# A change to a kernel

A Trainium2 kernel in raw Bass. Each change is traced through the code before it is run; then its result is given, and at the end why.

## The inputs

From the reference program:

~~~python
D_MODEL = 1024
BATCH = 1
SEQ = 256
DEPTH = 2
DEC_BATCH = 8
DEC_SEQ = 4
PAST_LEN = 1024
PAGE_SIZE = 128
N_A_LAYERS = DEPTH // 2
N_B_LAYERS = DEPTH - N_A_LAYERS
N_DENSE = (DEPTH + 1) // 2
N_MOE = DEPTH // 2
A_HEADS = 8
A_DQK = D_MODEL // (2 * A_HEADS)
A_DV = D_MODEL // A_HEADS
A_CHUNK = 64
GATE_CAP = 15.0
A_PROJ = A_HEADS * (2 * A_DQK + 2 * A_DV + 2)
B_HEADS = 8
Q_LORA = 384
KV_LORA = 256
NOPE_DIM = 128
ROPE_DIM = 64
B_DV = 128
ROPE_THETA = 10000.0
Q_BLOCK = 128
SOFTMAX_SCALE = (NOPE_DIM + ROPE_DIM) ** -0.5
D_FF = 2752
N_EXPERTS = 8
TOP_K = 2
D_FF_EXPERT = 3584
EPS = 1e-6
kernel_name = "yoco_mlstm_mla_moe_step"
~~~

The reference program's inputs, by name, type and shape:

~~~text
x_prompt: float32 [1, 256, 1024]
x_sample: float32 [8, 4, 1024]
state_C: float32 [1, 8, 8, 64, 128]
state_n: float32 [1, 8, 8, 64]
state_m: float32 [1, 8, 8]
cache_ckv: float32 [80, 128, 256]
cache_krope: float32 [80, 128, 64]
page_table: int32 [8, 8]
g_norm_a: float32 [1, 1024]
w_in_a: float32 [1, 1024, 3088]
b_gate_a: float32 [1, 16]
g_head_a: float32 [1, 8, 128]
w_out_a: float32 [1, 1024, 1024]
g_kv: float32 [1024]
w_dkv: float32 [1024, 320]
g_ckv: float32 [256]
w_uk: float32 [256, 8, 128]
w_uv: float32 [256, 8, 128]
g_norm_b: float32 [1, 1024]
w_dq: float32 [1, 1024, 384]
g_q: float32 [1, 384]
w_uq: float32 [1, 384, 1536]
w_o_b: float32 [1, 1024, 1024]
g_ffn_d: float32 [1, 1024]
w_gate_d: float32 [1, 1024, 2752]
w_up_d: float32 [1, 1024, 2752]
w_down_d: float32 [1, 2752, 1024]
g_ffn_m: float32 [1, 1024]
w_router: float32 [1, 1024, 8]
w_gate_m: float32 [1, 8, 1024, 3584]
w_up_m: float32 [1, 8, 1024, 3584]
w_down_m: float32 [1, 8, 3584, 1024]
g_final: float32 [1024]
~~~

## The kernel

This version passes the check below. Parts that the changes do not touch are left out, as marked.

~~~python
from contextlib import ExitStack
import concourse.bass as bass
from concourse import mybir
F32 = mybir.dt.float32
I32 = mybir.dt.int32
U32 = mybir.dt.uint32
F32R = mybir.dt.float32r
P = 128
D = 1024
DC = D // P
TP = 256
NB, NS = 8, 4
TS = NB * NS
T = TP + TS
TOK = [(0, P, 0), (P, P, 1), (TP, TS, 2)]
H = 8
HP = H // 2
# ... lines 18 to 21 left out
CT = CKV // P
# ... lines 23 to 28 left out
BUFS = 3
FF = 2752
FT = (FF + P - 1) // P
FLAST = FF - (FT - 1) * P
E = 8
FE = 3584
CW = 512
CE = FE // CW
KD = CW // P
SLOTS = 7
SLOTW = DC * CW
ARENA = 18368
HALFW = SLOTW // 2
HALVES = 7
STAGES = 3
ORDER = [("gate", 0), ("up", 0)] + [(kind, j + (kind != "down")) for j in range(CE - 1) for kind in ("gate", "up", "down")]
# ... lines 45 to 70 left out
def build(nc, i, out):
# ... lines 72 to 74 left out
    with ExitStack() as ctx:
# ... lines 76 to 80 left out
        with nc.sbuf_tensor("ring", [P, SLOTS, SLOTW], F32) as ring:
            pass
        mring = sb("mring", [P, HALVES, HALFW])
        sb("gap", [P, 4 * SLOTW - HALVES * HALFW])
        wpart = sb("wpart", [P, STAGES, 2, HALFW], F32R)
        xT = sb("xT", [P, DC, T])
        xn = sb("xn", [P, DC, T])
        cs = sb("cs", [P, CCOLS])
        gT = sb("gT", [P, GROWS])
        wg = sb("wg", [P, DC, 2 * H])
        cols = sb("cols", [P, 16])
        tiny = sb("tiny", [H, 32])
        ints = sb("ints", [1, 8], I32)
# ... lines 94 to 99 stand in the diff
        bank = [ctx.enter_context(nc.psum_tensor(f"bank{n}", [P, 512], F32)) for n in range(5)]
        wide = ctx.enter_context(nc.psum_tensor("wide", [P, 3 * 512], F32))
        bank += [wide[:, 512 * n:512 * (n + 1)] for n in range(3)]
        def c(name, rows=P):
# ... lines 104 to 110 left out
        def area(at, *dims, rows=P):
            n = 1
            for d in dims:
                n *= d
            v = arena[0:rows, at:at + n]
            if len(dims) == 2:
                return v.rearrange("p (a b) -> p a b", a=dims[0])
            if len(dims) == 3:
                return v.rearrange("p (a b d) -> p a b d", a=dims[0], b=dims[1])
            return v
# ... lines 121 to 136 left out
        uT = area(17496, 3, 2 * H)
        eI, eC = area(17544, HP, TS), area(17672, HP * NB)
        xflat = xn[:, :, :].rearrange("p a b -> p (a b)")
        qbd = xflat[:, 0:HP * 288].rearrange("p (j n) -> p j n", j=HP)
# ... lines 141 to 148 stand in the diff
        qrope = area(4608, H, TP, rows=ROPE)
        qrs = area(4608 + H * TP, NB, H * NS, rows=ROPE)
        ckvT, krT = area(6912, CT, T), area(7488, T, rows=ROPE)
        ctok = area(7776, 3, CKV + ROPE)
# ... lines 153 to 191 left out
        names = """ld_const ld_x ld_gain ld_tiny ld_wg ld_state ld_ac ld_pages ld_wr ld_gf
            gt_full gt_ready bg_ready x_full x_ready sq_ready ss_full std_ready xn_ready
            ga_full ga_free gd_full gd_free gates_full lf_ready rows_ready uT_full uT_ready e_ready
            qe_ready inter_full inter_tok inter_ready s_full D_made exp_done W_made nd_full em_done h_made kd_made
            st_full st_free hsq_ready hss_full hstd_ready y_ready stored
            ckv_raw ckv_ready kr_ready cq_raw cq_ready ss2_full std2_ready sq2_ready
# ... lines 198 to 204 stand in the diff
        cr_full = [sem(f"cr_full{k}") for k in range(BUFS)]
        w_full = [sem(f"w_full{k}") for k in range(SLOTS)]
        half_full = [sem(f"half_full{k}") for k in range(HALVES)]
        w_in, w_out = i["w_in_a"][0], i["w_out_a"][0]
# ... lines 209 to 211 left out
        def chunk(name, w, c0, n):
            k = w.shape[0] // P
            chunks.append((name, [(k, n, 0, P, rows_of(w, c0, n))]))
# ... lines 215 to 223 left out
        FCH = [(n * CW, min(CW, FF - n * CW)) for n in range((FF + CW - 1) // CW)]
        for n, (a, w) in enumerate(FCH):
            chunk(f"gd{n}", i["w_gate_d"][0], a, w)
            chunk(f"ud{n}", i["w_up_d"][0], a, w)
        wd = i["w_down_d"][0]
        for m in range(DC):
            chunks.append((f"dd{m}", [
                (FT - 1, P, 0, P, wd[0:(FT - 1) * P, m * P:(m + 1) * P].rearrange("(c p) n -> p c n", p=P)),
                (1, P, (FT - 1) * P, FLAST, wd[(FT - 1) * P:FF, m * P:(m + 1) * P].rearrange("(c p) n -> p c n", c=1)),
            ]))
        chunk("dkv", i["w_dkv"], 0, CKV + ROPE)
        chunk("dq", i["w_dq"][0], 0, QL)
        chunk("uk", i["w_uk"].rearrange("c h n -> c (h n)"), 0, H * NOPE)
        for n in range(2):
            chunk(f"uq{n}", i["w_uq"][0], n * HP * (NOPE + ROPE), HP * (NOPE + ROPE))
        chunk("uv", i["w_uv"].rearrange("c h n -> c (h n)"), 0, hv)
        for n in range(2):
# ... lines 241 to 253 stand in the diff
            return (h + 2) % HALVES
        def loaded(it, h):
            return (half_full[place(h % IH)], it * (16 * IH // HALVES) + 16 * (h // HALVES + 1))
        def stage(h):
            return h % STAGES
        def turn_at(j):
            return 2 * ORDER.index(("gate", j + 1)) + 1 if j < CE - 1 else 2 * ORDER.index(("down", j - 1)) + 1
        def after(kind, j):
            return STAGES + 2 * (ORDER.index((kind, j)) + 1)
        block = ctx.enter_context(nc.Block())
        @block.tensor
# ... lines 265 to 271 stand in the diff
                n_ga[0] += 1
                return bank[(n_ga[0] - 1) % 2]
            def out_d():
                if n_gd[0] >= 2:
                    pe.wait_ge(S["gd_free"], n_gd[0] - 1)
                n_gd[0] += 1
                return bank[2 + (n_gd[0] - 1) % 2]
            def done_a(ins, last_of=None):
                ins.then_inc(S["ga_full"], 1)
                if last_of:
                    release[CH[last_of]] = (S["ga_full"], n_ga[0])
            def done_d(ins, last_of=None):
                ins.then_inc(S["gd_full"], 1)
                if last_of:
                    release[CH[last_of]] = (S["gd_full"], n_gd[0])
            def product(o, pairs):
# ... lines 288 to 293 stand in the diff
                for m in range(chunks_):
                    pe.wait_ge(S["sq_ready"], first + m + 1)
                    ins = pe.matmul(bank[7][:, 0:T], ones, sq[:, m, :], start=(m == 0), stop=(m == chunks_ - 1))
                ins.then_inc(S["ss_full"], 1)
# ... lines 298 to 312 left out
            for m in range(HP):
                o = out_d()
                for k in range(DC):
                    if m == 0:
                        pe.wait_ge(S["xn_ready"], k + 1)
# ... lines 318 to 322 left out
            product(bank[5][0:H, 0:T], [(wg[:, k, H:2 * H], xn[:, k, :]) for k in range(DC)]).then_inc(S["gates_full"], 1)
# ... lines 324 to 361 left out
            pe.wait_ge(S["ga_free"], n_ga[0])
# ... lines 363 to 375 left out
            pe.wait_ge(S["gd_free"], n_gd[0])
# ... lines 377 to 389 left out
            def attend(h):
                if h:
                    pe.wait_ge(S["h_made"], h)
                pe.matmul(bank[4][:, 0:T], ident[0:H, h:h + 1].to_broadcast([H, P]), rA, start=True,
                          stop=True).then_inc(S["m_full"], 1)
# ... lines 395 to 438 left out
            for m in range(DC):
                name = f"out{m // 4}"
                arrived(name)
                w = wview(name, DC, CW)
                o = out_d()
                for k in range(DC):
                    if m == 0:
                        pe.wait_ge(S["y_ready"], k + 1)
# ... lines 447 to 479 stand in the diff
            pe.wait_ge(S["xn_ready"], 3 * DC)
            for m in range(CT + 1):
                rows = P if m < CT else ROPE
                o = out_d()
                ins = product(o[0:rows, 0:T], [(w[:, k, m * P:m * P + rows], hn[:, k, :]) for k in range(DC)])
                done_d(ins, "dkv" if m == CT else None)
            pe.wait_ge(S["xn_ready"], 4 * DC)
            arrived("dq")
            w = wview("dq", DC, QL)
            pe.wait_ge(S["gd_free"], GD_CQ)
# ... lines 490 to 525 left out
            def latent_q(h):
                pe.wait_ge(S["ga_free"], ga_q + 2 * (h + 1))
# ... lines 528 to 540 left out
            pe.wait_ge(S["gd_free"], n_gd[0])
# ... lines 542 to 572 left out
            def cache_transposes(b):
                pe.wait_ge(ck_full[b % BUFS], 16 * NPG * (b // BUFS + 1))
                for g in range(6):
# ... lines 576 to 580 left out
                    part, half = g // 2, g % 2
                    for pg in range(4):
                        page = half * 4 + pg
                        src = ctk[b % BUFS][:, page, part * P:(part + 1) * P] if part < CT else crk[b % BUFS][:, page, :]
# ... lines 585 to 644 left out
            for m in range(DC):
# ... lines 646 to 649 left out
                for k in range(DC):
                    if m == 0:
                        pe.wait_ge(S["gd_free"], heads_out - DC + k + 1)
# ... lines 653 to 655 left out
            pe.wait_ge(S["xn_ready"], 5 * DC)
# ... lines 657 to 667 left out
            pe.wait_ge(S["gd_free"], n_gd[0])
# ... lines 669 to 676 left out
            def gather(half):
# ... lines 678 to 682 left out
                ins.then_inc(S["misc_full"], 1)
            pe.wait_ge(S["p_made"], 1)
            gather(0)
            gather(1)
            pe.wait_ge(S["tables_ready"], 1)
            n_items = pe.value_load(ints[0:1, 0:1], min_val=E, max_val=ITEMS)
            with pe.Fori(0, n_items) as it:
# ... lines 690 to 699 stand in the diff
                    else:
                        pe.wait_ge(S["misc_free"], it * (SHARED - 1) + (max(1, use) if use <= 10 else use - 1))
                def rows(kind, j, o):
                    for half in range(2):
                        w = parts(2 * ORDER.index((kind, j)) + half, DC // 2)
                        for q in range(DC // 2):
                            m = half * DC // 2 + q
                            ins = split_product(o, [x[:, m, :] for x in xg], [p[:, q, :] for p in w], m == 0, m == DC - 1)
                        ins.then_inc(S["used"], 1)
                def gate(j):
                    pe.wait_ge(S["gu_done"], it * CE + 1 + max(0, j - 1))
# ... lines 711 to 713 left out
                def turn(j):
                    pe.wait_ge(S["gu_done"], it * CE + 1 + j + 1)
# ... lines 716 to 718 left out
                    ins.then_inc(S["misc_full"], 1)
                def down(j):
                    pe.wait_ge(S["misc_free"], it * (SHARED - 1) + j + 3)
                    if j == 0:
                        pe.wait_ge(S["y_free"], it + 1)
                    for half in range(2):
# ... lines 725 to 732 left out
                        ins.then_inc(S["used"], 1)
                pe.wait_ge(S["xg_ready"], it + 1)
# ... lines 735 to 739 left out
                ins.then_inc(S["misc_full"], 1)
# ... lines 741 to 752 left out
                pe.wait_ge(S["y_free"], it + 2)
                for u, (t0, tn, tt) in enumerate(TOK):
                    for half in range(2):
                        n = 1 + CE + 2 + 2 * u + half
                        free(n)
                        pe.matmul(bank[6 + n % 2][0:tn, :], PTg[:, t0:t0 + tn], ysb[:, half * CW:(half + 1) * CW],
                                  start=True, stop=True).then_inc(S["misc_full"], 1)
        @block.vector
        def _(v):
            chain = [0]
            def link(ins):
# ... lines 764 to 769 stand in the diff
                v.wait_ge(S["gd_full"], n_gd[0])
                return bank[2 + (n_gd[0] - 1) % 2]
            def free_d(ins):
                ins.then_inc(S["gd_free"], 1)
            def normalise(k, chunks_, src, gname, dst, ready, first=True, every=True):
                if first:
                    v.wait_ge(S["std_ready"], k + 1)
                    link(v.reciprocal(stdv(k), stdv(k)))
                for m in range(chunks_):
                    ins = v.scalar_tensor_tensor(out=dst[:, m, :], in0=src[:, m, :], scalar=gain(gname, m),
                                                 in1=stdv(k), op0=ALU.mult, op1=ALU.mult)
                    if every or m == chunks_ - 1:
# ... lines 782 to 785 left out
            v.tensor_scalar(tiny[:, 2:4], tiny[:, 0:2], 1.0 / CAP, None, ALU.mult).then_inc(S["bg_ready"], 1)
            for m in range(DC):
                v.wait_ge(S["x_full"], m + 1)
                v.tensor_copy(xT[:, m, :], bank[m % 2][:, 0:T]).then_inc(S["x_ready"], 1)
# ... lines 790 to 798 left out
            m0 = tiny[:, 8:16]
# ... lines 800 to 823 left out
            v.tensor_scalar(rM, rM, -1.0, None, ALU.mult).then_inc(S["rows_ready"], 1)
# ... lines 825 to 833 left out
            v.wait_ge(S["ga_free"], HP)
            link(v.memset(xflat[:, 0:HP * 288], 0.0))
            v.tensor_tensor(qdiag, qT[:, :, TP:T].rearrange("p j (b s) -> p j b s", s=NS),
                            eI[:, :, :].rearrange("p j (b s) -> p j b s", s=NS), ALU.mult).then_inc(S["qe_ready"], 1)
# ... lines 838 to 865 left out
            for h in range(H):
# ... lines 867 to 873 left out
                v.tensor_tensor(Wt[0:TS, TP + P:WM], Dh[h % 2][0:TS, TP + P:WM], s[0:TS, TP + P:WM],
                                ALU.mult).then_inc(S["W_made"], 1)
# ... lines 876 to 884 left out
                v.tensor_tensor(xn[:, h, TP:T], inN[:, h, :], den[:, TP:T], ALU.mult).then_inc(S["h_made"], 1)
# ... lines 886 to 891 left out
            def mask_keys(b):
                v.tensor_scalar(kmb[b % 2], Ke[0:TS, 2, :], c("bsel", TS)[:, b:b + 1], None, ALU.mult).then_inc(S["kd_made"], 1)
            v.wait_ge(S["gd_free"], n_gd[0])
            mask_keys(0)
            mask_keys(1)
            for b in range(NB):
                for g in range(2):
# ... lines 899 to 901 left out
                    for jj in range(2):
                        j = 2 * g + jj
                        ins = v.scalar_tensor_tensor(out=Ce[:, j, b, :], in0=Ce[:, j, b, :],
                                                     scalar=eC[:, j * NB + b:j * NB + b + 1],
                                                     in1=o[:, jj * 129:jj * 129 + 129], op0=ALU.mult, op1=ALU.add)
# ... lines 907 to 909 left out
            for h in range(H):
                v.wait_ge(S["hstd_ready"], h + 1)
                link(v.reciprocal(den, bank[4 + h % 2][:, 0:T]))
                link(v.scalar_tensor_tensor(out=xn[:, h, :], in0=xn[:, h, :], scalar=gain("g_head_a", h), in1=den,
                                            op0=ALU.mult, op1=ALU.mult))
                v.tensor_tensor(oT[:, h, :], oT[:, h, :], xn[:, h, :], ALU.mult).then_inc(S["y_ready"], 1)
            def residual():
                for m in range(DC):
                    o = in_d()
                    free_d(v.tensor_tensor(xT[:, m, :], xT[:, m, :], o[:, 0:T], ALU.add))
# ... lines 920 to 931 stand in the diff
                o = in_d()
                free_d(v.tensor_copy(raw[:, m, :], o[:, 0:T]))
            o = in_d()
            free_d(v.tensor_copy(rtmp[0], o[0:ROPE, 0:T]))
            def rotate(n, src):
                v.wait_ge(S["rot_full"], n)
                v.tensor_tensor(rt2, bank[4][0:ROPE, 0:T], c("sin", ROPE), ALU.mult)
                link(v.tensor_tensor(src, src, c("cos", ROPE), ALU.mult))
            rotate(1, rtmp[0])
            v.tensor_tensor(krT, rtmp[0], rt2, ALU.add).then_inc(S["kr_ready"], 1)
            normalise(3, CT, raw, "g_ckv", ckvT, "ckv_ready", every=False)
            for m in range(QT):
                o = in_d()
# ... lines 945 to 954 left out
            for h in range(H):
# ... lines 956 to 958 left out
                v.tensor_tensor(qrs[:, :, h * NS:(h + 1) * NS], rt_[:, TP:T].rearrange("p (b s) -> p b s", s=NS),
                                rt2[:, TP:T].rearrange("p (b s) -> p b s", s=NS), ALU.add).then_inc(S["qr_ready"], 1)
# ... lines 961 to 965 left out
            def softmax_max(n, s, rows, mask_at, mask):
# ... lines 967 to 971 left out
                v.tensor_scalar(nb, mx, -SCALE, None, ALU.mult).then_inc(S["max_ready"], 1)
# ... lines 973 to 983 left out
            for u, (h, q) in enumerate(units):
                keys = (q + 1) * P
                p = prob2[u % 2][:, 0:keys]
                v.tensor_scalar(p, p, reciprocal_sum(u, P), None, ALU.mult).then_inc(S["p_ready"], 1)
# ... lines 988 to 995 left out
            def cache_evac(b):
                for g in (1, 3, 5):
                    n = 6 * b + g
                    v.wait_ge(S["tp_full"], n + 1)
                    part, half = g // 2, g % 2
# ... lines 1001 to 1010 left out
            for b in range(NB):
# ... lines 1012 to 1024 left out
                v.tensor_scalar(osb, bank[3][0:TS, 0:CKV], rs, None, ALU.mult).then_inc(S["os_ready"], 1)
# ... lines 1026 to 1049 left out
            v.tensor_tensor(mk, mk, mc("valid").unsqueeze(2).to_broadcast([P, 3, E]), ALU.mult).then_inc(S["mask_ready"], 1)
            v.tensor_tensor(gk[:, :, 1:2], top[:, :, 1:2], top[:, :, 0:1], ALU.subtract).then_inc(S["mask_ready"], 1)
            v.wait_ge(S["gk_exp"], 1)
# ... lines 1053 to 1077 left out
            link(v.tensor_scalar(nf[:, 0:1], cum[:, 2 * E - 1:2 * E], float(E), None, ALU.add))
            link(v.tensor_tensor(cum, cum, fl, ALU.subtract))
            for j in range(EXTRA):
                link(v.scalar_tensor_tensor(out=sel, in0=cum, scalar=float(j), in1=fl, op0=ALU.is_equal, op1=ALU.mult))
                link(v.tensor_tensor(s16, sel, mc("eidx"), ALU.mult))
                link(v.reduce_sum(nf[:, 1 + j:2 + j], s16, AX.X))
                link(v.tensor_tensor(s16, sel, mc("kbase"), ALU.mult))
                link(v.reduce_sum(nf[:, 6:7], s16, AX.X))
                for src, dst in ((pos, posI), (gt, gateI)):
                    link(v.tensor_tensor(p48.rearrange("p a (e k) -> p a e k", k=2),
                                         src.unsqueeze(3).to_broadcast([P, 3, E, 2]),
                                         sel.rearrange("p (e k) -> p e k", k=2).unsqueeze(1).to_broadcast([P, 3, E, 2]), ALU.mult))
                    link(v.reduce_sum(dst[:, :, E + j:E + j + 1], p48, AX.X))
                link(v.tensor_scalar(posI[:, :, E + j], posI[:, :, E + j], nf[:, 6:7], None, ALU.subtract))
# ... lines 1092 to 1099 stand in the diff
                low(xgp[:, 1, cut], bank[6 + half][:, :], xgp[:, 0, cut]).then_inc(S[("misc_free", "xg_ready")[half]], 1)
            def split(it, h):
                v.wait_ge(S["hi_ready"], it * IH + h + 1)
                low(wpart[:, stage(h), 1, :], mring[:, place(h % IH), :], wpart[:, stage(h), 0, :]).then_inc(S["lo_ready"], 1)
            take_tokens(0, 1)
            take_tokens(1, 2)
            v.memset(cols[0:1, 12:13], 0.0).then_inc(S["gu_done"], 1)
            v.memset(cols[0:1, 15:16], 0.0).then_inc(S["used"], STAGES)
            v.memset(cols[0:1, 13:14], 0.0).then_inc(S["y_free"], 1)
            for h in range(STAGES):
                split(0, h)
            with v.Fori(0, n_items) as it:
                base = it * SHARED + 2
                for h in range(STAGES, IH + STAGES):
                    split(it, h)
                    for j in range(CE):
                        first = 2 * ORDER.index(("up", j))
                        if h == first + 3:
                            v.wait_ge(S["silu_done"], it * CE + j + 1)
                            v.wait_ge(S["used"], it * IH + after("up", j))
                            v.tensor_tensor(hh[j % 2], sl[j % 2], bank[2 + j % 2][:, :], ALU.mult).then_inc(S["gu_done"], 1)
                        if h == turn_at(j) + 2:
                            v.wait_ge(S["hh_hi"], it * CE + j + 1)
                            low(hhp[:, j % 2, 1, :], bank[6 + (1 + j) % 2][:, :], hhp[:, j % 2, 0, :]).then_inc(S["misc_free"], 1)
                    if h == 6:
                        v.wait_ge(S["misc_full"], base + 1)
                        v.tensor_copy(PTg, bank[6][:, 0:T]).then_inc(S["misc_free"], 1)
# ... lines 1127 to 1129 left out
                    if h == IH:
                        v.wait_ge(S["used"], it * IH + after("down", CE - 1))
                        v.tensor_copy(ysb[:, 0:CW], bank[4][:, :])
                        v.tensor_copy(ysb[:, CW:D], bank[5][:, :]).then_inc(S["y_free"], 1)
                    if h == IH + 1:
                        take_tokens(1, it * 2 + 4)
                for u, (t0, tn, tt) in enumerate(TOK):
                    for half in range(2):
                        n = 1 + CE + 2 + 2 * u + half
                        v.wait_ge(S["misc_full"], base + n + 1)
                        a = acc[0:tn, tt, half * CW:(half + 1) * CW]
                        v.tensor_tensor(a, a, bank[6 + n % 2][0:tn, :], ALU.add).then_inc(S["misc_free"], 1)
            v.memset(cols[0:1, 14:15], 0.0).then_inc(S["acc_done"], 1)
            for t0, tn, tt in TOK:
                v.wait_ge(S["fin_ss"], tt + 1)
                s = cols[0:tn, 8 + tt:9 + tt]
                link(v.reciprocal(s, s))
                v.scalar_tensor_tensor(out=acc[0:tn, tt, :], in0=acc[0:tn, tt, :], scalar=s, in1=gfin[0:tn, :],
                                       op0=ALU.mult, op1=ALU.mult).then_inc(S["fin_ready"], 1)
        @block.scalar
        def _(a):
# ... lines 1151 to 1157 left out
                n_link[0] += 1
                ins.then_inc(S["achain"], 1)
                a.wait_ge(S["achain"], n_link[0])
            def in_a():
# ... lines 1162 to 1169 stand in the diff
                a.wait_ge(S["ss_full"], k + 1)
                a.activation(stdv(k), bank[7][:, 0:T], ACT.Sqrt, bias=c("eps"), scale=1.0 / width).then_inc(S["std_ready"], 1)
            a.wait_ge(S["ld_const"], 16)
            squares(DC, xT, xn, "x_ready", 0)
# ... lines 1174 to 1180 left out
            for m in range(HP):
                o = in_a()
                a.activation(qT[:, m, :], o[:, 0:T], ACT.Copy, scale=DK ** -0.5).then_inc(S["ga_free"], 1)
            for m in range(DC):
                o = in_a()
                a.activation(oT[:, m, :], o[:, 0:T], ACT.Sigmoid).then_inc(S["ga_free"], 1)
# ... lines 1187 to 1191 left out
            for h in range(H):
                a.wait_ge(S["D_made"], h + 1)
                a.activation(Dh[h % 2], Dh[h % 2], ACT.Exp).then_inc(S["exp_done"], 1)
                a.wait_ge(S["m_full"], h + 1)
                a.activation(bank[4][:, 0:T], bank[4][:, 0:T], ACT.Exp).then_inc(S["em_done"], 1)
            a.wait_ge(S["h_made"], H)
            def head_square(h):
                if h >= 2:
                    a.wait_ge(S["hss_full"], h - 1)
                a.activation(Dh[h % 2][:, 0:T], xn[:, h, :], ACT.Square).then_inc(S["hsq_ready"], 1)
            head_square(0)
            for h in range(H):
                if h + 1 < H:
                    head_square(h + 1)
                a.wait_ge(S["hss_full"], h + 1)
                b4 = bank[4 + h % 2][:, 0:T]
# ... lines 1208 to 1220 stand in the diff
            squares(QT, raw, cq, "gd_free", GD_CQ)
            root(4, QL)
            a.wait_ge(S["kr_ready"], 1)
            a.wait_ge(S["cq_ready"], 1)
            for h in range(H):
                if h >= 2:
                    a.wait_ge(S["qr_ready"], h - 1)
                    a.wait_ge(S["gd_full"], GD_QL + CT * (h - 1))
                o = in_a()
                a.activation(qn[h % 2], o[:, 0:T], ACT.Copy).then_inc(S["ga_free"], 1)
                o = in_a()
                a.activation(rtmp[h % 2], o[0:ROPE, 0:T], ACT.Copy).then_inc(S["ga_free"], 1)
# ... lines 1233 to 1240 left out
            def cache_evac(b):
                for g in (0, 2, 4):
                    a.wait_ge(S["tp_full"], 6 * b + g + 1)
                    part, half = g // 2, g % 2
# ... lines 1245 to 1256 left out
            squares(DC, xT, acc_sq, "gd_free", GD_MOE - DC)
            root(5, D)
            a.wait_ge(S["mask_ready"], 2)
            a.activation(gk[:, :, 1:2], gk[:, :, 1:2], ACT.Exp).then_inc(S["gk_exp"], 1)
            a.wait_ge(S["tables_ready"], 1)
            n_items = a.value_load(ints[0:1, 0:1], min_val=E, max_val=ITEMS)
            def take_tokens(half, full, count):
                a.wait_ge(S["misc_full"], full)
                a.activation(xgp[:, 0, half * CW:(half + 1) * CW], bank[6 + half][:, :], ACT.Copy).then_inc(S["xg_hi"], 1)
            def split(it, h):
                a.wait_ge(*loaded(it, h))
                a.wait_ge(S["used"], it * IH + h + 1)
                a.activation(wpart[:, stage(h), 0, :], mring[:, place(h % IH), :], ACT.Copy).then_inc(S["hi_ready"], 1)
# ... lines 1270 to 1277 stand in the diff
            with a.Fori(0, n_items) as it:
                for h in range(STAGES, IH + STAGES):
                    split(it, h)
                    for j in range(CE):
                        first = 2 * ORDER.index(("gate", j))
                        if h == first + 3:
                            a.wait_ge(S["used"], it * IH + after("gate", j))
                            a.wait_ge(S["gu_done"], it * CE + 1 + max(0, j - 1))
                            a.activation(sl[j % 2], bank[j % 2][:, :], ACT.Silu).then_inc(S["silu_done"], 1)
                        if h == turn_at(j) + 2:
                            a.wait_ge(S["misc_full"], it * SHARED + 2 + 1 + j + 1)
                            a.activation(hhp[:, j % 2, 0, :], bank[6 + (1 + j) % 2][:, :], ACT.Copy).then_inc(S["hh_hi"], 1)
# ... lines 1290 to 1293 left out
            a.wait_ge(S["acc_done"], 1)
            for t0, tn, tt in TOK:
                s = cols[0:tn, 8 + tt:9 + tt]
                link(a.activation(xtk[0:tn, tt, :], acc[0:tn, tt, :], ACT.Square, accum_out=s))
                a.activation(s, s, ACT.Sqrt, bias=c("eps", tn), scale=1.0 / D).then_inc(S["fin_ss"], 1)
        @block.gpsimd
        def _(g):
# ... lines 1301 to 1309 left out
            g.dma_start(out[2][0, 0].rearrange("h k v -> k h v"), Cp[:, :, 0:DV]).then_inc(S["stored"], 16)
            g.dma_start(out[3][0, 0].rearrange("h k -> k h"), Cp[:, :, DV]).then_inc(S["stored"], 16)
            g.dma_start(out[4][0].rearrange("a h -> h a"), tiny[:, 16:17]).then_inc(S["stored"], 16)
            g.dma_start(out[9][0].rearrange("b h -> h b"), tiny[:, 17:17 + NB]).then_inc(S["stored"], 16)
            g.wait_ge(S["st_free"], HP + 2 * NB)
            for h in range(H):
                r, j = (h % 2) * DK, h // 2
                g.dma_start(out[7][0][:, h].rearrange("b k v -> k b v"), Ce[r:r + DK, j, :, 0:DV]).then_inc(S["stored"], 16)
                g.dma_start(out[8][0][:, h].rearrange("b k -> k b"), Ce[r:r + DK, j, :, DV]).then_inc(S["stored"], 16)
            def load_rotary(b):
                with g.Fori(0, NPG) as j:
                    page = g.value_load(pages[0:1, bass.ds(j + b * NPG, 1)], min_val=0, max_val=i["cache_krope"].shape[0] - 1)
# ... lines 1322 to 1328 stand in the diff
            g.wait_ge(S["gd_free"], GD_QL)
            for n, (dst_c, dst_r) in enumerate(((out[5][0], out[6][0]), (out[10], out[11]))):
                for dst, a0, a1 in ((dst_c, 0, CKV), (dst_r, CKV, CKV + ROPE)):
                    if n == 0:
                        g.dma_start(dst.rearrange("(t p) c -> p t c", p=P), ctok[:, 0:2, a0:a1]).then_inc(S["kv_stored"], 16)
                    else:
                        g.dma_start(dst.rearrange("b s c -> (b s) c"), ctok[0:TS, 2, a0:a1]).then_inc(S["kv_stored"], 16)
            for b in range(2, NB):
                if b == 2:
                    g.wait_ge(*release[CH["uq1"]])
# ... lines 1339 to 1345 left out
            g.wait_ge(S["kv_stored"], 64)
        @block.sync
        def _(sp):
            sp.dma_start(xtok[:, 0, :], i["x_prompt"][0, 0:P, :]).then_inc(S["ld_x"], 16)
            sp.dma_start(xtok[:, 1, :], i["x_prompt"][0, P:TP, :]).then_inc(S["ld_x"], 16)
            sp.dma_start(xtok[0:TS, 2, :], i["x_sample"].rearrange("b s d -> (b s) d")).then_inc(S["ld_x"], 16)
            sp.dma_start(cs[:, :], i["const"]).then_inc(S["ld_const"], 16)
            for name, rows in GAINS:
                src = i[name][0] if len(i[name].shape) > 1 else i[name]
                if len(src.shape) == 1:
                    src = src.rearrange("(r n) -> r n", n=P)
                sp.dma_start(Dh[0][G0[name]:G0[name] + rows, 0:P], src).then_inc(S["ld_gain"], 16)
            def load_cache(b):
                with sp.Fori(0, NPG) as j:
                    page = sp.value_load(pages[0:1, bass.ds(j + b * NPG, 1)], min_val=0, max_val=i["cache_ckv"].shape[0] - 1)
                    sp.dma_start(ctk[b % BUFS][:, bass.ds(j, 1), :],
# ... lines 1362 to 1376 stand in the diff
                if kind != "down":
                    src = w[bass.ds(e, 1), half * D // 2:(half + 1) * D // 2, j * CW:(j + 1) * CW]
                else:
                    src = w[bass.ds(e, 1), j * CW + half * CW // 2:j * CW + (half + 1) * CW // 2, :]
                sp.dma_start(mring[:, place(h), :].rearrange("p (c n) -> p c n", c=a),
                             src.rearrange("e (c p) n -> p (e c) n", p=P)).then_inc(half_full[place(h)], 16)
            def item_rest(it, e):
                h0 = 2 * ORDER.index(("down", 0))
                for h in range(HALVES, IH):
                    if h != h0:
                        sp.wait_ge(S["lo_ready"], it * IH + h - HALVES + 1)
                        expert_half(e, h)
                    if h == h0 + 1:
                        expert_half(e, h0)
            def item_first(it, e, halves=range(HALVES)):
# ... lines 1392 to 1398 stand in the diff
                        if b == 2:
                            sp.wait_ge(*release[CH["uq1"]])
                        else:
                            sp.wait_ge(S["av_full"], b - BUFS + 1)
                        load_cache(b)
                sp.wait_ge(*release[under[h]])
                expert_half(0, h)
            with sp.Fori(0, E - 1) as it:
# ... lines 1407 to 1409 left out
            def expert(number):
                return sp.value_load(ints[0:1, number], min_val=0, max_val=E - 1)
            sp.wait_ge(S["tables_ready"], 1)
# ... lines 1413 to 1420 left out
            for t0, tn, tt in TOK:
                sp.wait_ge(S["fin_ready"], tt + 1)
                dst = out[0][0, t0:t0 + tn, :] if tt < 2 else out[1].rearrange("b s d -> (b s) d")
                sp.dma_start(dst, acc[0:tn, tt, :]).then_inc(S["outs"], 16)
            sp.wait_ge(S["outs"], 48)
            sp.wait_ge(S["stored"], 16 * STORES_A)
GA_FFN = HP + DC
GD_FFN = HP + 6 + 3 + DC
GD_CKV = GD_FFN + FT + DC
# ... lines 1430 to 1432 left out
STORES_A = 4 + 2 * H
def shape_constants():
# ... lines 1435 to 1438 left out
    parts = {
# ... lines 1440 to 1454 left out
        parts[name] = np.concatenate([tab, tab, np.zeros((P - ROPE, T))])
# ... lines 1456 to 1491 left out
~~~

## The check

Each version is built for the chip and then run in the instruction-level simulator with its race detector on. The run must end, and the outputs must be finite and agree with the reference within bounds. A version can fail by a data race, a semaphore race, a deadlock, NaN or inf, wrong values, a read of memory that it has not written, or a refusal by the build. The simulator fills memory that was never written with NaN and refuses most reads of bytes that still belong to an earlier tile. The race detector takes semaphore waits and drains, with what follows from them, as order. Queue order serves between TensorE's matmuls and transposes, except in the row-tile case below; on another engine it does not order a compute instruction's write after an earlier compute instruction's read, whatever the distance. It also counts as data races, when nothing orders them, two engines on one PSUM bank and 32-partition quadrant, reads included; two matmuls from different row tiles of one tiling mode into one bank and quadrant; and two Pool instructions in which different Q7 cores both read or both write the same 16 partitions, the cores being counted from each operand's start partition. A wait on an engine's compute instruction covers its earlier compute instructions. Most reads of SBUF or PSUM bytes last written under another tensor's name are refused, padding included.

## Change 1, to the kernel above

~~~diff
--- before.py
+++ after.py
@@ -94,6 +94,8 @@
         pages = sb("pages", [1, NB * NPG], I32)
         with nc.sbuf_tensor("arena", [P, ARENA], F32) as arena:
             pass
+        with nc.sbuf_tensor("ffparts", [P, 2 * (FT + DC) * T], F32R) as ffparts:
+            pass
         sb("below", [P, ARENA - 2 * D - 4 * CW])
         xgp = sb("xgp", [P, 2, D], F32R)
         hhp = sb("hhp", [P, 2, 2, CW], F32R)
@@ -141,8 +143,9 @@
         qdiag = xflat[:, 0:HP * 288].rearrange("p (j b s) -> p j b s", j=HP, s=TS + NS)[:, :, 0:NB, 0:NS]
         itok = xflat[0:TS, HP * 288:HP * 288 + H * (DV + 1)].rearrange("p (h n) -> p h n", h=H)
         den = area(17832, T)
-        hT = area(0, FT, T)
-        sg = [area(6336, T), area(6624, T)]
+        hp = ffparts[:, 0:2 * FT * T].rearrange("p (s f t) -> p s f t", s=2, f=FT)
+        xp = ffparts[:, 2 * FT * T:].rearrange("p (s f t) -> p s f t", s=2, f=DC)
+        sg = [area(17280, T), area(17568, T), area(17856, T)]
         hn = area(0, DC, T)
         qlat = area(0, CT, H, TP)
         qls = area(CT * H * TP, CT, NB, H * NS)
@@ -198,7 +201,7 @@
             uk_ready qn_ready rr_ready qr_ready rot_full ql_ready
             sc_full max_ready p_exp p_ready pt_full pt_ready ol_full ol_ready av_full os_ready tp_full tpa_free tpd_free
             lg_full mask_ready rank_full tables_ready p_made
-            hi_ready lo_ready used silu_done hh_hi xg_hi gu_done misc_full m_full xg_ready gk_exp acc_done fin_ss kv_stored misc_free y_full y_free
+            f_hi f_lo f_used xp_hi xp_lo hp_hi hp_lo hi_ready lo_ready used silu_done hh_hi xg_hi gu_done misc_full m_full xg_ready gk_exp acc_done fin_ss kv_stored misc_free y_full y_free
             dchain achain fin_sq fin_ready outs""".split()
         S = {n: sem(n) for n in names}
         ck_full = [sem(f"ck_full{k}") for k in range(BUFS)]
@@ -241,13 +244,39 @@
             chunk(f"wo{n}", i["w_o_b"][0], n * CW, CW)
         NPRE = len(chunks)
         CH = {name: n for n, (name, _) in enumerate(chunks)}
-        arrive, slot_sum = [], [0] * SLOTS
+        slot_of = list(range(SLOTS)) + [n % 4 for n in range(CH["uq0"] + 1 - SLOTS)] + [4, 5, 6, 0]
+        arrive, slot_sum, behind = [], [0] * SLOTS, []
         for n, (_, parts) in enumerate(chunks):
-            slot_sum[n % SLOTS] += 16 * len(parts)
-            arrive.append(slot_sum[n % SLOTS])
+            slot_sum[slot_of[n]] += 16 * len(parts)
+            arrive.append(slot_sum[slot_of[n]])
+            behind.append(([None] + [b for b in range(n) if slot_of[b] == slot_of[n]])[-1])
         release = {}
+        FHALF = []
+        for n, (_, w) in enumerate(FCH):
+            for a in range(0, w, 2 * P):
+                if w - a < P:
+                    break
+                FHALF += [(f"gd{n}", a, min(2 * P, w - a)), (f"ud{n}", a, min(2 * P, w - a))]
+                if w - a < 2 * P:
+                    break
+        FGU = len(FHALF)
+        for m in range(DC):
+            FHALF += [(f"dd{m}", 0, FT // 2), (f"dd{m}", FT // 2, FT // 2)]
+        for h, (name, _, _) in enumerate(FHALF):
+            release[CH[name]] = (S["f_lo"], h + 1)
+        def fview(tensor, h):
+            name, a, w = FHALF[h]
+            k = DC if h < FGU else w
+            w = w if h < FGU else P
+            return tensor[:, 0:k * w].rearrange("p (c n) -> p c n", c=k)
+        def f_consumed(h):
+            if h < FGU:
+                last = min(2 * (h // 2) + 2, FT)
+                return (S["ga_full"], GA_FFN + last) if h % 2 == 0 else (S["gd_full"], GD_FFN + last)
+            m = (h - FGU) // 2
+            return (S["f_used"], m + 1) if (h - FGU) % 2 == 0 else (S["gd_full"], GD_FFN + FT + m + 1)
         def wview(name, k, n):
-            s = CH[name] % SLOTS
+            s = slot_of[CH[name]]
             return ring[:, s, 0:k * n].rearrange("p (c n) -> p c n", c=k)
         SHARED = 1 + CE + 2 + 6
         def place(h):
@@ -265,7 +294,7 @@
         def _(pe):
             n_ga, n_gd = [0], [0]
             def arrived(name):
-                pe.wait_ge(w_full[CH[name] % SLOTS], arrive[CH[name]])
+                pe.wait_ge(w_full[slot_of[CH[name]]], arrive[CH[name]])
             def out_a():
                 if n_ga[0] >= 2:
                     pe.wait_ge(S["ga_free"], n_ga[0] - 1)
@@ -288,6 +317,10 @@
                 for n, (w, x) in enumerate(pairs):
                     ins = pe.matmul(o, w, x, start=(n == 0), stop=(n == len(pairs) - 1))
                 return ins
+            def split_product(o, a, b, start, stop):
+                pe.matmul(o, a[0], b[0], start=start, stop=False)
+                pe.matmul(o, a[1], b[0], start=False, stop=False)
+                return pe.matmul(o, a[0], b[1], start=False, stop=stop)
             def sum_squares(k, chunks_, sq, first):
                 if k:
                     pe.wait_ge(S["std_ready"], k)
@@ -447,33 +480,36 @@
                     ins = pe.matmul(o[:, 0:T], w[:, k, (m % 4) * P:(m % 4 + 1) * P], oT[:, k, :], start=(k == 0), stop=(k == DC - 1))
                 done_d(ins, name if m % 4 == 3 else None)
             sum_squares(1, DC, xn, DC)
-            pe.wait_ge(S["xn_ready"], 2 * DC)
-            for f in range(FT):
-                n, q = f // 4, f % 4
-                rows = P if f < FT - 1 else FLAST
-                arrived(f"gd{n}")
-                arrived(f"ud{n}")
-                wide_ = FCH[n][1]
-                last = q == 3 or f == FT - 1
-                w = wview(f"gd{n}", DC, wide_)
-                o = out_a()
-                ins = product(o[0:rows, 0:T], [(w[:, k, q * P:q * P + rows], xn[:, k, :]) for k in range(DC)])
-                done_a(ins, f"gd{n}" if last else None)
-                w = wview(f"ud{n}", DC, wide_)
-                o = out_d()
-                ins = product(o[0:rows, 0:T], [(w[:, k, q * P:q * P + rows], xn[:, k, :]) for k in range(DC)])
-                done_d(ins, f"ud{n}" if last else None)
-            up_done = n_gd[0]
-            for m in range(DC):
-                arrived(f"dd{m}")
-                w = wview(f"dd{m}", FT, P)
-                o = out_d()
-                if m == 0:
-                    pe.wait_ge(S["gd_free"], up_done)
-                for k in range(FT):
-                    rows = P if k < FT - 1 else FLAST
-                    ins = pe.matmul(o[:, 0:T], w[0:rows, k, :], hT[0:rows, k, :], start=(k == 0), stop=(k == FT - 1))
-                done_d(ins, f"dd{m}")
+            for h in range(FGU):
+                pe.wait_ge(S["f_lo"], h + 1)
+                w = [fview(wpart[:, h % STAGES, part, :], h) for part in range(2)]
+                for q in range((FHALF[h][2] + P - 1) // P):
+                    f = 2 * (h // 2) + q
+                    rows = P if f < FT - 1 else FLAST
+                    o = out_a() if h % 2 == 0 else out_d()
+                    for k in range(DC):
+                        if f == 0 and h == 0:
+                            pe.wait_ge(S["xp_lo"], k + 1)
+                        ins = split_product(o[0:rows, 0:T], [p[:, k, q * P:q * P + rows] for p in w],
+                                            [xp[:, part, k, :] for part in range(2)], k == 0, k == DC - 1)
+                    (done_a if h % 2 == 0 else done_d)(ins)
+            for h in range(FGU, len(FHALF)):
+                pe.wait_ge(S["f_lo"], h + 1)
+                w = [fview(wpart[:, h % STAGES, part, :], h) for part in range(2)]
+                first = (h - FGU) % 2 == 0
+                if first:
+                    o = out_d()
+                for q in range(FT // 2):
+                    f = FHALF[h][1] + q
+                    rows = P if f < FT - 1 else FLAST
+                    if h < FGU + 2:
+                        pe.wait_ge(S["hp_lo"], f + 1)
+                    ins = split_product(o[:, 0:T], [p[0:rows, q, :] for p in w],
+                                        [hp[0:rows, part, f, :] for part in range(2)], f == 0, f == FT - 1)
+                if first:
+                    ins.then_inc(S["f_used"], 1)
+                else:
+                    done_d(ins)
             sum_squares(2, DC, xn, 2 * DC)
             arrived("dkv")
             w = wview("dkv", DC, CKV + ROPE)
@@ -690,10 +726,6 @@
                 def parts(h, a):
                     pe.wait_ge(S["lo_ready"], it * IH + h + 1)
                     return [wpart[:, stage(h), part, :].rearrange("p (c n) -> p c n", c=a) for part in range(2)]
-                def split_product(o, x, w, start, stop):
-                    pe.matmul(o, x[0], w[0], start=start, stop=False)
-                    pe.matmul(o, x[1], w[0], start=False, stop=False)
-                    return pe.matmul(o, x[0], w[1], start=False, stop=stop)
                 def free(use):
                     if use == 11:
                         pe.wait_ge(S["xg_ready"], it + 2)
@@ -764,6 +796,8 @@
                 chain[0] += 1
                 ins.then_inc(S["dchain"], 1)
                 v.wait_ge(S["dchain"], chain[0])
+            def low(dst, src, high):
+                return v.tensor_tensor(dst, src, high.bitcast(F32), ALU.subtract)
             n_gd = [0]
             def in_d():
                 n_gd[0] += 1
@@ -920,12 +954,37 @@
             residual()
             normalise(1, DC, xT, "g_ffn_d", xn, "xn_ready")
             v.wait_ge(S["stored"], 16 * STORES_A)
-            for f in range(FT):
-                rows = P if f < FT - 1 else FLAST
+            for m in range(DC):
+                v.wait_ge(S["xp_hi"], m + 1)
+                low(xp[:, 1, m, :], xn[:, m, :], xp[:, 0, m, :]).then_inc(S["xp_lo"], 1)
+            def add_residual(m):
                 o = in_d()
-                v.wait_ge(S["ga_free"], GA_FFN + f + 1)
-                free_d(v.tensor_tensor(hT[0:rows, f, :], sg[f % 2][0:rows, :], o[0:rows, 0:T], ALU.mult))
-            residual()
+                free_d(v.tensor_tensor(xT[:, m, :], xT[:, m, :], o[:, 0:T], ALU.add))
+            for h, (name, a0, w) in enumerate(FHALF):
+                v.wait_ge(S["f_hi"], h + 1)
+                dst, high = (fview(wpart[:, h % STAGES, part, :], h) for part in (1, 0))
+                if h < FGU:
+                    ins = low(dst, wview(name, DC, FCH[int(name[2:])][1])[:, :, a0:a0 + w], high)
+                else:
+                    src = wview(name, FT, P)[:, a0:a0 + w, :]
+                    if a0:
+                        low(dst[:, 0:w - 1, :], src[:, 0:w - 1, :], high[:, 0:w - 1, :])
+                        ins = low(dst[0:FLAST, w - 1, :], src[0:FLAST, w - 1, :], high[0:FLAST, w - 1, :])
+                    else:
+                        ins = low(dst, src, high)
+                ins.then_inc(S["f_lo"], 1)
+                if h % 2 and 3 <= h < FGU + 2:
+                    tiles = [(f, P if f < FT - 1 else FLAST) for f in (h - 3, h - 2)]
+                    for f, rows in tiles:
+                        o = in_d()
+                        v.wait_ge(S["ga_free"], GA_FFN + f + 1)
+                        free_d(v.tensor_tensor(sg[f % 3][0:rows, :], sg[f % 3][0:rows, :], o[0:rows, 0:T], ALU.mult))
+                    for f, rows in tiles:
+                        v.wait_ge(S["hp_hi"], f + 1)
+                        low(hp[0:rows, 1, f, :], sg[f % 3][0:rows, :], hp[0:rows, 0, f, :]).then_inc(S["hp_lo"], 1)
+                if h % 2 and h >= FGU + 3:
+                    add_residual((h - FGU - 3) // 2)
+            add_residual(DC - 1)
             normalise(2, DC, xT, "g_kv", hn, "xn_ready")
             normalise(2, DC, xT, "g_norm_b", xn, "xn_ready", first=False)
             for m in range(CT):
@@ -1092,8 +1151,6 @@
             v.tensor_copy(ints[0:1, 0:2 + EXTRA], nf[0:1, 0:2 + EXTRA]).then_inc(S["tables_ready"], 1)
             v.wait_ge(S["tables_ready"], 1)
             n_items = v.value_load(ints[0:1, 0:1], min_val=E, max_val=ITEMS)
-            def low(dst, src, high):
-                return v.tensor_tensor(dst, src, high.bitcast(F32), ALU.subtract)
             def take_tokens(half, count):
                 v.wait_ge(S["xg_hi"], count)
                 cut = slice(half * CW, (half + 1) * CW)
@@ -1162,8 +1219,10 @@
                 n_ga[0] += 1
                 a.wait_ge(S["ga_full"], n_ga[0])
                 return bank[(n_ga[0] - 1) % 2]
-            def squares(chunks_, src, dst, sem_, first):
-                for m in range(chunks_):
+            def high(dst, src):
+                return a.activation(dst, src, ACT.Copy)
+            def squares(chunks_, src, dst, sem_, first, m0=0):
+                for m in range(m0, m0 + chunks_):
                     a.wait_ge(S[sem_], first + m + 1)
                     a.activation(dst[:, m, :], src[:, m, :], ACT.Square).then_inc(S["sq_ready"], 1)
             def root(k, width):
@@ -1208,13 +1267,43 @@
                 a.activation(b4, b4, ACT.Sqrt, bias=c("eps"), scale=1.0 / DV).then_inc(S["hstd_ready"], 1)
             squares(DC, xT, xn, "gd_free", GD_FFN - DC)
             root(1, D)
-            for f in range(FT):
-                rows = P if f < FT - 1 else FLAST
-                o = in_a()
-                if f >= 2:
-                    a.wait_ge(S["gd_free"], GD_FFN + f - 1)
-                a.activation(sg[f % 2][0:rows, :], o[0:rows, 0:T], ACT.Silu).then_inc(S["ga_free"], 1)
-            squares(DC, xT, xn, "gd_free", GD_CKV - DC)
+            for m in range(DC):
+                a.wait_ge(S["xn_ready"], DC + m + 1)
+                if m == 0:
+                    a.wait_ge(S["stored"], 16 * STORES_A)
+                high(xp[:, 0, m, :], xn[:, m, :]).then_inc(S["xp_hi"], 1)
+            for h, (name, a0, w) in enumerate(FHALF):
+                a.wait_ge(w_full[slot_of[CH[name]]], arrive[CH[name]])
+                if h < STAGES:
+                    a.wait_ge(*release[CH[("v0", "v1", "out0")[h]]])
+                else:
+                    a.wait_ge(*f_consumed(h - STAGES))
+                dst = fview(wpart[:, h % STAGES, 0, :], h)
+                if h < FGU:
+                    ins = high(dst, wview(name, DC, FCH[int(name[2:])][1])[:, :, a0:a0 + w])
+                else:
+                    src = wview(name, FT, P)[:, a0:a0 + w, :]
+                    if a0:
+                        high(dst[:, 0:w - 1, :], src[:, 0:w - 1, :])
+                        ins = high(dst[0:FLAST, w - 1, :], src[0:FLAST, w - 1, :])
+                    else:
+                        ins = high(dst, src)
+                ins.then_inc(S["f_hi"], 1)
+                if h % 2 == 0 and 2 <= h < FGU + 1:
+                    for f in (h - 2, h - 1):
+                        rows = P if f < FT - 1 else FLAST
+                        o = in_a()
+                        if f >= 3:
+                            a.wait_ge(S["hp_lo"], f - 2)
+                        a.activation(sg[f % 3][0:rows, :], o[0:rows, 0:T], ACT.Silu).then_inc(S["ga_free"], 1)
+                if h % 2 and 3 <= h < FGU + 2:
+                    for f in (h - 3, h - 2):
+                        rows = P if f < FT - 1 else FLAST
+                        a.wait_ge(S["gd_free"], GD_FFN + f + 1)
+                        high(hp[0:rows, 0, f, :], sg[f % 3][0:rows, :]).then_inc(S["hp_hi"], 1)
+                if h % 2 == 0 and h >= FGU + 4:
+                    squares(1, xT, xn, "gd_free", GD_CKV - DC, (h - FGU - 4) // 2)
+            squares(2, xT, xn, "gd_free", GD_CKV - DC, DC - 2)
             root(2, D)
             squares(CT, raw, ckvT, "gd_free", GD_CKV)
             root(3, CKV)
@@ -1270,8 +1359,8 @@
             a.wait_ge(S["kv_stored"], 64)
             take_tokens(0, 1, 1)
             take_tokens(1, 2, 2)
-            for n in (NPRE - 4, NPRE - 3, NPRE - 2):
-                a.wait_ge(*release[n])
+            for name in ("uq1", "uv", "wo0"):
+                a.wait_ge(*release[CH[name]])
             for h in range(STAGES):
                 a.wait_ge(*loaded(0, h))
                 a.activation(wpart[:, stage(h), 0, :], mring[:, place(h), :], ACT.Copy).then_inc(S["hi_ready"], 1)
@@ -1322,7 +1411,8 @@
                     g.dma_start(crk[b % BUFS][:, bass.ds(j, 1), :],
                                 i["cache_krope"][bass.ds(page, 1), :, :].rearrange("g p c -> p g c")).then_inc(cr_full[b % BUFS], 16)
             g.wait_ge(S["stored"], 16 * STORES_A)
-            g.wait_ge(S["gd_free"], GD_FFN)
+            g.wait_ge(S["gd_full"], GD_FFN + FT)
+            g.wait_ge(S["hp_lo"], FT)
             g.wait_ge(S["ld_pages"], 16)
             load_rotary(0)
             load_rotary(1)
@@ -1362,15 +1452,19 @@
                                  i["cache_ckv"][bass.ds(page, 1), :, :].rearrange("g p c -> p g c")).then_inc(ck_full[b % BUFS], 16)
             for n, (name, parts) in enumerate(chunks):
                 if name == "dd4":
+                    sp.wait_ge(S["gd_full"], GD_FFN + FT)
+                    sp.wait_ge(S["hp_lo"], FT)
                     sp.wait_ge(S["stored"], 16 * STORES_A)
                     sp.wait_ge(S["ld_pages"], 16)
                     load_cache(0)
                     load_cache(1)
-                if n >= SLOTS:
-                    sp.wait_ge(*release[n - SLOTS])
+                if slot_of[n] >= 4 and n >= SLOTS:
+                    sp.wait_ge(S["gd_full"], GD_CKV)
+                elif n >= SLOTS:
+                    sp.wait_ge(*release[behind[n]])
                 for k, w, at, rows, src in parts:
-                    dst = ring[0:rows, n % SLOTS, at:at + k * w].rearrange("p (c n) -> p c n", c=k)
-                    sp.dma_start(dst, src).then_inc(w_full[n % SLOTS], 16)
+                    dst = ring[0:rows, slot_of[n], at:at + k * w].rearrange("p (c n) -> p c n", c=k)
+                    sp.dma_start(dst, src).then_inc(w_full[slot_of[n]], 16)
             def expert_half(e, h):
                 kind, j = ORDER[h // 2]
                 w, a, half = i[f"w_{kind}_m"][0], HALFW // CW if kind != "down" else KD // 2, h % 2
@@ -1392,7 +1486,7 @@
                 for h in halves:
                     sp.wait_ge(S["lo_ready"], it * IH + IH + h - HALVES + 1)
                     expert_half(e, h)
-            under = [NPRE - 7, NPRE - 7, NPRE - 6, NPRE - 6, NPRE - 5, NPRE - 1, NPRE - 1]
+            under = [CH[name] for name in ("dkv", "dkv", "dq", "dq", "uk", "wo1", "wo1")]
             for h in range(HALVES):
                 if h == 5:
                     for b in range(2, NB):
~~~

### Trace

1. Hunks in order.
   - `ffparts` (F32R) is shadow-allocated over the start of `arena`.
   - `hT` goes; `hp`, `xp` and three `sg` tiles come.
   - Seven semaphores are added.
   - `slot_of`/`behind` replace `n % SLOTS`; `FHALF`, `fview` and `f_consumed` are new.
   - PE: `arrived` is changed, `split_product` moves up, and the dense FFN is rewritten on banks 0–3.
   - Vector: `low` moves up; `xp`, weight and `hp` low halves are made, with residual adds interleaved.
   - Scalar: `high`, `squares(m0)`, the high halves and Silu.
   - The MoE waits use names.
   - Pool and SP start the cache loads under other waits; `under` uses names.

2. Sizes. FT = 22 and FLAST = 64. `ffparts` has 2·30·288 = 17280 columns: `hp` 0–12672, `xp` 12672–17280. `sg` runs 17280–18144, inside ARENA 18368. `below` + `xgp` + `hhp` = 14272 + 2048 + 2048 = 18368, so the real footprint is unchanged. Both ffparts and arena start at the same place because arena is closed before ffparts is opened.

3. FHALF. Five 512-wide chunks give two pairs each; the 192-wide one gives one pair of width 192. FGU = 22, total 38. `fview` uses 8·256 = 2048 = HALFW, 8·192 = 1536, or 11·128 = 1408: all fit. For h=20, q=1: f=21, rows=64, columns 128:192. For h=37, q=10: f=21, `p[0:64]`; the last block is written only on `0:FLAST`, and only those rows are read. `hp` f=21 is likewise written and read on 64 rows.

4. Slots. Is the list 36 long, and do the tails match? Eight leading chunks (index 7 = out1, agreeing with the old NPRE-4..-2 landing on slots 4, 5, 6), 12 gate/up, 8 down and 8 latent chunks make 36. The leading names are partly left out. `slot_of` = 7 + 25 + 4 = 36. Then dd0..dd3 take 1,2,3,0; dkv 1, dq 2, uk 3, uq0 0, uq1/uv/wo0 4,5,6, wo1 0. `place(h)` = (h+2)%7 puts halves 0,1 on slot 1, 2,3 on slot 2, 4 on slot 3 and 5,6 on slot 0; the new `under` names exactly those tenants.

5. `wpart` sits after mring (14336) and gap (2048), at 16384 = slot 4, and is 12288 = three slots. Could the first highs overwrite v0, v1 or out0 while PE reads them? Scalar has already waited `xn_ready` DC+m+1, which follows residual adds that waited for all the output matmuls, so every earlier PE read is finished whatever the hidden chunk order. On return, uq1 waits `gd_full` GD_CKV, the last down product, so wpart's readers are done before ring is written there. uv and wo0 wait the same.

6. Ring reuse. `release[CH[name]]` ends as the last half's `f_lo`; Vector's low waits `f_hi`, so both readers of the ring chunk are covered. Scalar waits `w_full` at `arrive`; the next DMA into that slot comes only after `f_lo`, which follows that wait, so no later increment can satisfy it. The two DMAs of a down chunk must both land for their 32.

7. wpart stage reuse. Scalar at h=3 waits `f_consumed(0)` = `ga_full` GA_FFN+2, the second gate tile. At h=25 it waits `f_used` 1, at h=26 `gd_full` GD_FFN+23. PE waited `f_lo` first, so Vector's read of the high half is also done. Vector's write of the low half follows `f_hi` of the same h.

8. Deadlock, first trips. PE h=0 fills banks 0,1; h=1 fills 2,3. Scalar h=2 runs Silu 0,1, freeing banks 0,1 for PE h=2. Vector h=3 makes low 3, multiplies f=0,1 and frees banks 2,3; Scalar h=3 then makes the `hp` highs on `gd_free`, and Vector waits `hp_hi`. Each waits on something earlier in the other's queue.

9. Middle and end. PE h=19 needs `gd_free` GD_FFN+18, given by Vector h=19 (f=16,17), which needs PE h=17 only. Scalar h=22 needs `gd_full` +20 (PE h=19) and then `hp_lo` 18 and 19 for f=20,21; Vector h=21 gives 20. PE h=22 needs `gd_free` +21, from Vector h=23, which needs Scalar h=23, whose `f_consumed(20)` is PE h=20. No cycle. Down: PE h=26 needs `gd_free` +23, from Vector h=25's `add_residual(0)`; Scalar h=26 squares m=0 on +23. Scalar covers m=0..5 at h=26..36 and m=6,7 afterwards; Vector covers 0..6 and then 7.

10. SP stops before dd4 for `gd_full` GD_FFN+22 and `hp_lo` 22. The latter needs Vector h=23, thus dd0 only, which is issued earlier in the queue; dd0's slot awaits gd4's `f_lo`. This closes without dd4.

11. `sg` rotation. Silu f=3 writes `sg[0]` after `hp_lo` 1, meaning Vector's last read of f=0; that read followed `hp_hi`, so Scalar's own read of f=0 is ordered too. Vector's multiply waits `ga_free`; Scalar's high waits `gd_free`; Vector's low waits `hp_hi`.

12. `xn`. Scalar and Vector read it for `xp`; Scalar overwrites it in `squares` at h=26 after `gd_free`, which Vector raised long after it waited `xp_hi`. Both reads are ordered. PE now reads `xp` after `xp_lo`. PE waits `hp_lo` f+1 for the first two down halves, which cover all 22 tiles. Later `xn_ready` counts are unchanged.

13. Operands. F32R tiles are written by Scalar and Vector and read by PE in matched pairs; bitcast reads stay under the same tensor name. Outputs are 288 of 512 columns in one bank. The Trainium skill's PSUM page says a `first_mm` clears the bank's bits over the written quadrants; each group owns its bank until freed, so no second group intrudes.

14. Arena after the FFN. `hn` (0–2304) is written by Vector after all `gd_full`, so `hp` reads are over. Cache loads 0 and 1 begin while PE still reads `hp`: do they lie above 12672? The places of `ctk` and `crk` are left out. Their waits free exactly `xp` (last up tile) and `sg` (`hp_lo` 22), which would suit caches at the top, two sets needing 5120 columns of the 5696 there. The pre-FFN stores are covered by `stored` on both Scalar and Vector before `xp` or `hp` is written. Whether some load made before the FFN into 6912–17280 is read later cannot be seen either.

15. Weighing. Printed waits close every wpart, ring, `sg`, `xn` and PSUM reuse, and the schedules end. The riskiest new access is the early cache load beside the live `hp`, closed as far as printed by `sp.wait_ge(S["hp_lo"], FT)` and `gd_full`; its addresses remain the doubt. The forecast is a pass.

Verdict before the run: it passes the check (chance of passing: 75 in 100).

### Result

The version passed the check.

## Why change 1 passed

A near version failed with a data race:

~~~text
RaceCondition: Single-core race (core 0)
WRITE(arena) without proper synchronization with prior op READ(arena) which is DVE instruction #339, but this WRITE is only synchronized with DVE instructions through #331. The current op is SDMA packets on SWDGE queue 0 (qPoolDynamic) engines 0,1,2,3,4,5,6,7,8,9,10,11,12,13,14,15 (#46 on engine 0).
Prior Instruction I-5208 : DVE TensorTensor wait:S[hp_hi]>=21 out=[dt.float32r@ffparts_set+12096:[[17280, 128], [1, 288]]] in=[dt.float32@arena_set+17856:[[18368, 128], [1, 288]], dt.float32@ffparts_set+5760:[[17280, 128], [1, 288]]] op=AluOpType.subtract  update:S[hp_lo]++1
[cut]
~~~

From that version to this one:

~~~diff
--- before.py
+++ after.py
@@ -1413,4 +1413,5 @@
             g.wait_ge(S["stored"], 16 * STORES_A)
             g.wait_ge(S["gd_full"], GD_FFN + FT)
+            g.wait_ge(S["hp_lo"], FT)
             g.wait_ge(S["ld_pages"], 16)
             load_rotary(0)
@@ -1453,4 +1454,5 @@
                 if name == "dd4":
                     sp.wait_ge(S["gd_full"], GD_FFN + FT)
+                    sp.wait_ge(S["hp_lo"], FT)
                     sp.wait_ge(S["stored"], 16 * STORES_A)
                     sp.wait_ge(S["ld_pages"], 16)
~~~

The most fragile place is the arena space shared by `sg` and the early cache loads. Without the `hp_lo` wait, Pool's first loads into `crk` could start while Vector was still on the last `sg` tiles, and `gd_full` does not cover that. `g.wait_ge(S["gd_full"], GD_FFN + FT)` proves PE finished up tile 21, for which PE needed `f_lo` 22, Vector's low half at h=21, and `gd_free` GD_FFN+20, Vector's multiply of f=19 in the same pass. Tiles 20 and 21 leave `sg` only at h=23.

The near version lacked the `hp_lo` wait. Its message names DVE instruction #339 reading `arena_set+17856`, which is `sg[2]`, and writing `ffparts_set+12096` = 6336 + 20·288, the low half of `hp` for f=20. The racing write comes from qPoolDynamic, so it is a Pool load into `crk`, ordered only through DVE instruction #331.

`g.wait_ge(S["hp_lo"], FT)` waits for 22, raised by f=21's low. By the check's rule a wait on an engine's compute instruction covers its earlier compute instructions, so f=20's read is included. Scalar's reads are ordered through `hp_hi`, which Vector awaited. The deciding rule comes from the check and the message. SP's identical line guards `load_cache`; whether that load also races without it was not run separately. The wait closes no cycle: `hp_lo` 22 needs dd0, issued before dd4.

On a chip. No chip run of this version is shown, and a pass in the simulator leaves that open.

The trace in hindsight. The forecast was right. Step 14 decided it, with step 10: it tied the `hp_lo` 22 wait to freeing `sg` before the cache loads, and step 15 named that wait as the closing line. Step 14 inferred the cache placement from sizes, because the addresses of `ctk` and `crk` are left out. The near run shows a Pool load reaching `sg[2]`, which agrees with a high placement. The pass settles, in the simulator, that neither cache load races with `hp` and that no earlier load into the `ffparts` columns is read later. Step 4's eight leading chunks also rest on left-out names.

To carry over. When a load goes into space shared with scratch tiles, find the last reader on every engine and check that the waits cover that reader; here a matmul's count did not cover Vector's later subtraction.
